# A change to a kernel

A Trainium2 kernel in Tile. Each change is traced through the code before it is run; then its result is given, and at the end why.

## The inputs

From the reference program:

~~~python
D_MODEL = 1024
BATCH = 1
SEQ = 512
DEPTH = 4
N_META = 16
N_MIXERS = 3
N_A = (DEPTH + 2) // 3
N_B = (DEPTH + 1) // 3
N_C = DEPTH // 3
DN_ALPHA = (2.0 * DEPTH) ** 0.25
DN_BETA = (8.0 * DEPTH) ** -0.25
LN_EPS = 1e-5
RMS_EPS = 1e-6
MLA_HEADS = 16
MLA_NOPE = 128
MLA_ROPE = 64
MLA_V = 128
MLA_Q_RANK = 256
MLA_KV_RANK = 128
MLA_IN = MLA_Q_RANK + MLA_KV_RANK + MLA_ROPE
ROPE_BASE = 10000.0
Q_BLOCK = 128
RW_HEAD = 64
RW_HEADS = D_MODEL // RW_HEAD
RW_DECAY_LORA = 64
RW_A_LORA = 64
RW_GATE_LORA = 160
RW_GN_EPS = 64e-5
LRU_WIDTH = 1280
LRU_BLOCKS = 5
LRU_BLOCK = LRU_WIDTH // LRU_BLOCKS
LRU_C = 8.0
LRU_CONV = 4
LRU_CONV_LEFT = 2
D_FF = 2816
FFN_CONV = 3
FFN_CONV_LEFT = 1
kernel_name = 'hybrid_mla_rwkv7_rglru_encoder'
~~~

The reference program's inputs, by name, type and shape:

~~~text
x: float32 [1, 512, 1024]
positions: int32 [1, 512]
meta_tokens: float32 [16, 1024]
ln_g: float32 [4, 2, 1024]
ln_b: float32 [4, 2, 1024]
ffn_w_in: float32 [4, 1024, 5632]
ffn_conv_w: float32 [4, 3, 2816]
ffn_conv_b: float32 [4, 2816]
ffn_w_out: float32 [4, 2816, 1024]
mla_w_in: float32 [2, 1024, 448]
mla_q_norm: float32 [2, 256]
mla_w_q_up: float32 [2, 256, 3072]
mla_kv_norm: float32 [2, 128]
mla_w_kv_up: float32 [2, 128, 16, 256]
mla_w_o: float32 [2, 2048, 1024]
rw_mu: float32 [1, 6, 1024]
rw_w_rkv: float32 [1, 3, 1024, 1024]
rw_w0: float32 [1, 2, 1024]
rw_w1: float32 [1, 2, 1024, 64]
rw_w2: float32 [1, 2, 64, 1024]
rw_a0: float32 [1, 2, 1024]
rw_a1: float32 [1, 2, 1024, 64]
rw_a2: float32 [1, 2, 64, 1024]
rw_g1: float32 [1, 1024, 160]
rw_g2: float32 [1, 160, 1024]
rw_k_k: float32 [1, 1024]
rw_k_a: float32 [1, 1024]
rw_r_k: float32 [1, 1024]
rw_gn_g: float32 [1, 1024]
rw_gn_b: float32 [1, 1024]
rw_w_o: float32 [1, 1024, 1024]
lru_w_in: float32 [1, 1024, 2560]
lru_conv_w: float32 [1, 4, 1280]
lru_conv_b: float32 [1, 1280]
lru_gate_w: float32 [1, 2, 2, 5, 256, 256]
lru_gate_b: float32 [1, 2, 2, 1280]
lru_lambda: float32 [1, 2, 1280]
lru_w_o: float32 [1, 1280, 1024]
~~~

## The kernel

This version passes the check below. Parts that the changes do not touch are left out, as marked.

~~~python
from contextlib import ExitStack
import numpy as np
import concourse.bass as bass
import concourse.tile as tile
from concourse import mybir
F32 = mybir.dt.float32
F32R = mybir.dt.float32r
I32 = mybir.dt.int32
AF = mybir.ActivationFunctionType
ALU = mybir.AluOpType
PSUM = bass.MemoryType.PSUM
DRAM = bass.MemoryType.DRAM
D = 1024
SEQ = 512
META = 16
T = META + SEQ
HT = T // 2
CT = HT // 3
KD = D // 128
DEPTH = 4
ALPHA = (2.0 * DEPTH) ** 0.25
# ... lines 22 to 26 left out
NW = SEQ // 64
LRU = 1280
KL = LRU // 128
# ... lines 30 to 59 left out
        self.at = {}
        self.n = 0
    def add(self, name, size):
        self.at[name] = (self.n, size // 128)
        self.n += size // 128
# ... lines 65 to 115 left out
        self.after = 650 + 4 * out.shape[0] * n / 360 if eng == "dma" else 0.0
class Eng:
    def __init__(self, key, engine):
        self.key, self.engine = key, engine
# ... lines 120 to 122 left out
class Streams:
# ... lines 124 to 127 left out
        self.free, self.seen, self.alias, self.slots, self.ends = {}, {}, {}, {}, set()
        self.warm, self.work, self.past, self.alone = None, 0.0, [(0.0, 0.0)], None
        self.count, self.streams, self.of = {}, [], {}
# ... lines 131 to 142 left out
    def add(self, name, gen, prio=0.0):
        self.streams.append([name, gen, prio, next(gen, None)])
# ... lines 145 to 151 left out
        self.of[id(t)] = (kind, lambda: t, t)
    def slot(self, kind, make):
        self.slots.setdefault(kind, []).append(make)
    def region(self, ap):
        key = self.alias.get(ap.tensor.name, ap.tensor.name)
        if str(ap.space).endswith(bass.MemoryType.DRAM):
            return key, 0, 1, ap.offset, ap.offset + sum(s * (n - 1) for s, n in ap.ap) + 1
        (ps, pn), free = ap.ap[0], ap.ap[1:]
# ... lines 160 to 163 left out
    def ready(self, op):
        t = 0.0
        for aps, write in ((op.outs, True), (op.ins, False)):
            for ap in aps:
                key, p0, p1, lo, hi = self.region(ap)
# ... lines 169 to 172 left out
    def emit(self, op, start):
# ... lines 174 to 179 left out
        for aps, write in ((op.ins, False), (op.outs, True)):
            for ap in aps:
                key, p0, p1, lo, hi = self.region(ap)
# ... lines 183 to 186 left out
    def step(self, s):
# ... lines 188 to 192 left out
        elif item[0] == "take":
            makes = self.slots[item[1]]
            if not makes:
                return False
            make = makes.pop(0)
# ... lines 198 to 200 left out
        elif item[0] == "give":
            kind, make, _ = self.of.pop(id(item[1]))
            self.slots[kind].append(make)
            self.send(s, None)
        elif item[0] == "alone":
# ... lines 206 to 209 left out
        elif item[0] == "mark":
            self.ends.add(item[1])
# ... lines 212 to 221 left out
    def did(self, end, work):
        self.past.append((end, work))
        self.work += work
        while self.past[0][0] < end - TICK:
            self.work -= self.past.pop(0)[1]
# ... lines 227 to 235 left out
    def run(self):
        while self.streams:
            moved = True
            while moved:
                moved = False
                for s in list(self.streams):
                    while s[3] is not None and not isinstance(s[3], Op) and self.step(s):
                        moved = True
                    if s[3] is None:
                        self.ends.add(s[0])
# ... lines 246 to 248 left out
            for s in self.streams:
                if isinstance(s[3], Op) and not (s[3].eng == "pe" and self.alone not in (None, s)):
                    r = self.ready(s[3])
                    ready.append((max(self.free.get(s[3].eng, 0.0), r), r, s))
# ... lines 253 to 255 left out
            first = min(ready, key=lambda x: x[:2])
            best = max((x for x in ready if x[2][3].eng == first[2][3].eng and x[0] <= first[0] + self.slack),
                       key=lambda x: (x[2][2], -x[1]))
            t, _, s = best
# ... lines 260 to 263 left out
class Kern:
    def __init__(self, ctx, tc, a):
# ... lines 266 to 268 left out
        pool = lambda name, bufs, **k: ctx.enter_context(tc.tile_pool(reuse_waits="tile", name=name, bufs=bufs, **k))
# ... lines 270 to 275 left out
        self.ident = self.const.tile([128, 128], F32, name="ident")
        nc.sync.dma_start(self.ident, a["ident"])
        self.ones = self.const.tile([128, 2], F32, name="ones")
        nc.vector.memset(self.ones, 1.0)
        self.h = self.act.tile([128, KD, T], F32, name="h")
    def psum(self, es, mm, sm, tmp=None):
        if tmp is not False:
# ... lines 283 to 288 stand in the diff
        self.xs = ExitStack()
        xp = self.xs.enter_context(self.tc.tile_pool(reuse_waits="tile", name="xp", bufs=1))
        self.xhi = xp.tile([128, KD, T], F32R, name="xhi")
        self.xlo = xp.tile([128, KD, T], F32R, name="xlo")
    def open_w(self):
        self.ws = ExitStack()
        self.wp = self.ws.enter_context(self.tc.tile_pool(reuse_waits="tile", name="wp", bufs=4))
# ... lines 296 to 301 stand in the diff
    def weights(self, src, cols):
        return self.weights_raw(src, cols)[1:]
    def weights_raw(self, src, cols):
        nc = self.nc
        raw = self.wp.tile([128, 1024], F32, name="wraw", tag="wraw", bufs=3)
        hi = self.wp.tile([128, 1024], F32R, name="whi", tag="whi")
        lo = self.wp.tile([128, 1024], F32R, name="wlo", tag="wlo")
        nc.sync.dma_start(raw[:, :cols], src)
        nc.scalar.copy(hi[:, :cols], raw[:, :cols])
        nc.vector.tensor_tensor(out=lo[:, :cols], in0=raw[:, :cols], in1=hi[:, :cols].bitcast(F32), op=ALU.subtract)
        return raw, hi, lo
    def split(self, hi, lo, src):
        nc = self.nc
        nc.scalar.copy(hi, src)
        nc.vector.tensor_tensor(out=lo, in0=src, in1=hi.bitcast(F32), op=ALU.subtract)
# ... lines 317 to 321 left out
    def lin(self, ps, pieces, x, halves):
        first, last = pieces[0][1], pieces[-1][1] + pieces[-1][2] - 1
        for w, k0, n in pieces:
# ... lines 325 to 332 stand in the diff
        return ap.rearrange("p (h t) -> p h t", h=2)
    def rsqrt(self, v, shape):
        nc = self.nc
        y = self.tiny.tile(shape, F32, name="rs_y", tag="rs_y")
        t = self.tiny.tile(shape, F32, name="rs_t", tag="rs_t")
        nc.vector.tensor_scalar(out=y.bitcast(I32), in0=v.bitcast(I32), scalar1=-0.5, scalar2=1597463007.0,
                                op0=ALU.mult, op1=ALU.add)
        for _ in range(3):
            nc.vector.tensor_tensor(out=t, in0=y, in1=y, op=ALU.mult)
# ... lines 342 to 349 stand in the diff
            zt = self.h[:, m, s]
# ... lines 351 to 368 stand in the diff
            self.lin(ps[m], w, x, (0, 1))
            for half in range(2):
                z(m, half)
        ws = {}
# ... lines 373 to 386 stand in the diff
                nc.tensor.matmul(st[:CT, 2 * c + q:2 * c + q + 1], lhsT=acc[:, q, c * CT:(c + 1) * CT],
                                 rhs=self.ones[:, :1], start=True, stop=True)
        m2 = self.tiny.tile([CT, 3, 2], F32, name="m2", tag="m2")
        nc.vector.tensor_scalar(out=m2, in0=st[:CT, 0:6].rearrange("p (c q) -> p c q", q=2), scalar1=1.0 / D,
                                scalar2=None, op0=ALU.mult)
# ... lines 392 to 429 stand in the diff
            nc.scalar.copy(hi[:, cut], x[:, cut])
            nc.vector.tensor_tensor(out=lo[:, cut], in0=x[:, cut], in1=hi[:, cut].bitcast(F32), op=ALU.subtract)
# ... lines 432 to 453 stand in the diff
            ts = [fp.tile([128, 3, K2, HT], F32R, name=n) for n in ("thi", "tlo")]
# ... lines 455 to 477 stand in the diff
                for k in range(K2):
                    self.mm3(ps, w, (slice(None), slice(k * 128, k * 128 + 128)), pairs[p], (slice(None), k), k == 0, k == K2 - 1)
                (c11, c12), (c21, c22) = L["c"]
                p1, u = L["u"]
                add = lambda out, x: nc.vector.tensor_tensor(out=out, in0=x, in1=ps, op=ALU.add)
                if p == 1:
                    nc.scalar.copy(p1, ps)
                elif p == 2:
# ... lines 486 to 508 stand in the diff
                    key = (i, kind)
                    for p in ORDER[2:] if key in head else ORDER:
                        L = product(key, p)
                    dst = L["t"]
                    live.pop(key)
                    for j in range(2):
                        f = 2 * i + j
                        if kind == 0:
# ... lines 517 to 523 stand in the diff
                                nc.vector.scalar_tensor_tensor(out=c, in0=gp[:, q:q + T], scalar=self.p(f"fc_w{l}{q}", f), in1=c,
                                                               op0=ALU.mult, op1=ALU.add)
                            nc.scalar.activation(out=c, in_=c, func=AF.Silu)
                            cs.append(c)
# ... lines 528 to 552 stand in the diff
        self.sin = self.const.tile([128, T], F32, name="sin")
        with self.tc.tile_pool(reuse_waits="tile", name="rope", bufs=1) as rp:
            col = rp.tile([128, 2], F32, name="rcol")
            nc.sync.dma_start(col, a["rope_cols"])
            pi = rp.tile([128, SEQ], I32, name="pi")
            nc.sync.dma_start(pi, a["pos"].to_broadcast([128, SEQ]))
            ang = rp.tile([128, T], F32, name="ang")
            nc.sync.dma_start(ang[:, :META], a["meta_pos"])
            nc.vector.tensor_copy(ang[:, META:], pi)
            nc.vector.tensor_scalar(out=ang[:, META:], in0=ang[:, META:], scalar1=float(META), scalar2=None, op0=ALU.add)
# ... lines 563 to 587 left out
    def mla(self, l, j):
        nc, a = self.nc, self.a
        x = (self.xhi, self.xlo)
        with ExitStack() as es, ExitStack() as e1:
            self.psum(e1, 3, 2, es)
            mp = es.enter_context(self.tc.tile_pool(reuse_waits="tile", name=f"mla{j}", bufs=1))
            ps, w = {}, {}
            for half in range(2):
                for m in range(3):
# ... lines 597 to 602 stand in the diff
            for m in range(3):
                nc.scalar.activation(out=self.two(sq[m]), in_=ps[m][:, :, :HT], func=AF.Square)
            nc.vector.tensor_tensor(out=sq[0], in0=sq[0], in1=sq[1], op=ALU.add)
            for m in range(3):
                g = self.p(f"mla_qn{j}", m) if m < 2 else self.p(f"mla_kvn{j}")
                nc.scalar.activation(out=self.two(t[m]), in_=ps[m][:, :, :HT], func=AF.Identity, scale=g)
            st = self.sm.tile([128, 512], F32, name="st", tag="st")
            for q in range(2):
                for c in range(6):
                    nc.tensor.matmul(st[:CT, 6 * q + c:6 * q + c + 1], lhsT=sq[2 * q][:, c * CT:(c + 1) * CT],
                                     rhs=self.ones[:, :1], start=True, stop=True)
            v = self.tiny.tile([CT, 2, 6], F32, name="v2", tag="v2")
            for q, n in ((0, Q_RANK), (1, KV_RANK)):
                nc.vector.tensor_scalar(out=v[:, q], in0=st[:CT, 6 * q:6 * q + 6], scalar1=1.0 / n, scalar2=RMS_EPS,
                                        op0=ALU.mult, op1=ALU.add)
            r = self.rsqrt(v, [CT, 2, 6])
            e1.close()
            with ExitStack() as e2:
# ... lines 621 to 627 stand in the diff
        pe, ve, ac, po, dq = sch.pe, sch.dve, sch.act, sch.pool, sch.dma
        take, give, wait, spawn, mark = sch.take, sch.give, sch.wait, sch.spawn, sch.mark
        pp = es.enter_context(tc.tile_pool(reuse_waits="tile", name=f"mlap{j}", bufs=1, space=PSUM))
        def tl(shape, name, dt=F32, tag=None, bufs=1):
            return mp.tile(shape, dt, name=name, tag=tag or name, bufs=bufs)
        def bank(name, n):
            return sch.named(pp.tile([128, n, 512], F32, name=name, tag=name), name, 1)
        for kind, n, banks in (("s", 2, 2), ("pj", 4, 1)):
            for q in range(n):
                sch.slot(kind, lambda name=f"{kind}{q}", banks=banks: bank(name, banks))
        def slots(kind, items):
            for x in items:
                sch.slot(kind, lambda x=x: x)
        slots("w", [(self.wp.tile([128, 1024], F32, name="wraw", tag="wraw", bufs=3), self.wp.tile([128, 1024], F32R, name="whi", tag="whi"),
                     self.wp.tile([128, 1024], F32R, name="wlo", tag="wlo")) for _ in range(2)])
        sch.taken("w", w3)
        slots("p", [(tl([128, T], "p", tag="p", bufs=4), tl([128, 4], f"pst{q}")) for q in range(4)])
        prem = [tl([96, GRP], f"prem{b}", F32R) for b in range(2)]
        slots("ph", [(tl([128, 4, GRP], f"ph{q}", F32R), tl([128, 4, GRP], f"pl{q}", F32R), prem[q]) for q in range(2)])
        slots("ol", [(tl([128, T], f"olhi{q}", F32R), tl([128, T], f"ollo{q}", F32R)) for q in range(2)])
        slots("uv", [(tl([128, 256], "uvr"), tl([128, 256], "uvhi", F32R), tl([128, 256], "uvlo", F32R))])
# ... lines 649 to 656 left out
        H = [slice(half * HT, (half + 1) * HT) for half in range(2)]
        A = slice(None)
# ... lines 659 to 667 left out
        def split(hi, lo, src):
            yield ac.copy(hi, src)
            yield ve.tensor_tensor(out=lo, in0=src, in1=hi.bitcast(F32), op=ALU.subtract)
        def scaled(hi, lo, src):
            yield ac.activation(out=hi, in_=src, func=AF.Copy, scale=SCALE)
            yield ve.scalar_tensor_tensor(out=lo, in0=src, scalar=SCALE, in1=hi.bitcast(F32), op0=ALU.mult, op1=ALU.subtract)
        def load(w, src, cols):
            yield dq.dma_start(w[0][:, :cols], src)
            yield from split(w[1][:, :cols], w[2][:, :cols], w[0][:, :cols])
        def mm3(o, w, ws, x, xs, start, stop):
            for i, (p, q) in enumerate(((0, 0), (0, 1), (1, 0))):
                yield pe.matmul(o, lhsT=w[p][ws], rhs=x[q][xs], start=start and i == 0, stop=stop and i == 2)
        def latents(q):
            for half, s in enumerate(H):
                bc = yield take("pj")
                for c in range(3):
                    yield pe.matmul(bc[:, 0, c * CT:(c + 1) * CT], lhsT=r[:, q, 3 * half + c:3 * half + c + 1].to_broadcast([CT, 128]),
                                    rhs=self.ident[:CT, :CT], start=True, stop=True)
                for m in ((2,) if q else (0, 1)):
                    yield ve.tensor_tensor(out=t[m][:, s], in0=t[m][:, s], in1=bc[:, 0, :HT], op=ALU.mult)
                    if q:
                        yield from split(ckv[0][:, s], ckv[1][:, s], t[m][:, s])
                    else:
                        yield from split(cq[0][:, m, s], cq[1][:, m, s], t[m][:, s])
                yield give(bc)
# ... lines 693 to 696 left out
        def keys():
            w = w3
            for s in H:
                ps = yield take("pj")
                for k in range(KD):
                    yield from mm3(ps[:, 0, :HT], w[1:], (A, slice(128 * k, 128 * k + 128)), (self.xhi, self.xlo), (A, k, s), k == 0, k == KD - 1)
# ... lines 703 to 708 left out
            yield ve.tensor_tensor(out=kb, in0=u[0:64], in1=ka[0:64].bitcast(F32), op=ALU.subtract)
        def tokens():
# ... lines 711 to 715 left out
            tp = yield take("pj")
            for kt in range(4):
                yield pe.transpose(tp[:, 0, kt * 128:(kt + 1) * 128], t[2][:, kt * 128:(kt + 1) * 128], self.ident)
# ... lines 719 to 791 left out
        def values(g):
# ... lines 793 to 823 left out
            while c < GRP:
# ... lines 825 to 828 left out
                yield from split(olat[hd][0][:, at:at + n], olat[hd][1][:, at:at + n], o[:, 0, c:c + n])
# ... lines 830 to 833 left out
        def head_out(hd):
# ... lines 835 to 842 left out
            for s in H:
                ps = yield take("pj")
                yield from mm3(ps[:, 0, :HT], uvs[hp][1:], (A, slice(128 * e, 128 * e + 128)), olat[hd], (A, s), True, True)
                yield from split(self.xhi[:, hd % 8, s], self.xlo[:, hd % 8, s], ps[:, 0, :HT])
                yield give(ps)
            yield give(olat.pop(hd))
            if e:
                yield give(uvs.pop(hp))
            if hd % 4 == 3 and hd < HEADS - 1:
                yield spawn(f"wo{hd // 4}", out(hd // 4), prio("w", (hd + 1) * T / GRP))
        def out(q):
            if q:
                yield wait(f"wo{q - 1}")
            for m in range(KD):
                w = yield take("w")
                yield from load(w, a["mla_o"][j, m, q // 2][:, 512 * (q % 2):512 * (q % 2) + 512], 512)
                for s in H:
                    ps = yield take("pj")
                    for k in range(4):
                        yield from mm3(ps[:, 0, :HT], w[1:], (A, slice(128 * k, 128 * k + 128)), (self.xhi, self.xlo),
                                       (A, 4 * (q % 2) + k, s), k == 0, k == 3)
                    yield ve.scalar_tensor_tensor(out=h[:, m, s], in0=h[:, m, s], scalar=1.0 if q else ALPHA, in1=ps[:, 0, :HT],
# ... lines 865 to 879 left out
    def rglru(self, l):
        nc, a = self.nc, self.a
        x = (self.xhi, self.xlo)
        with ExitStack() as es:
            self.psum(es, 3, 2)
            lp = es.enter_context(self.tc.tile_pool(reuse_waits="tile", name="lru", bufs=1))
            def big(name, bufs=1):
                return lp.tile([128, T], F32, name=name, tag=name, bufs=bufs)
# ... lines 888 to 890 left out
            e, s, s2, q = (lp.tile([128, n], F32, name=f"sp{i}") for i in range(4))
            sp = lp.tile([128, 2, n], F32, name="sp")
# ... lines 893 to 908 left out
            gb = lp.tile([128, 4 * KL], F32, name="gb")
            nc.vector.tensor_scalar(out=gb, in0=self.par[:, ob:ob + 4 * KL], scalar1=0.5, scalar2=None, op0=ALU.mult)
            yhi = lp.tile([128, KL, T], F32R, name="yhi")
            ylo = lp.tile([128, KL, T], F32R, name="ylo")
            head = [(0, 0), (0, 1), (1, 0)]
            got = {}
            def proj(key, halves=(0, 1)):
                if key not in got:
                    got[key] = (self.psum2(), self.weights(a["lru_in"][key[0], key[1]], 1024))
                ps, w = got[key]
# ... lines 919 to 926 stand in the diff
                    t = 2 * b + i
                    ps = got.pop((0, t))[0] if (0, t) in head else proj((0, t))
                    up = lp.tile([128, T + 3], F32, name="up", tag="up", bufs=2)
                    nc.gpsimd.memset(up[:, 0:2], 0.0)
# ... lines 931 to 938 left out
                    self.split(us[0][:, i], us[1][:, i], c)
                    u.append(c)
                gel = []
                for i in range(2):
                    t = 2 * b + i
                    ps = got.pop((1, t))[0] if (1, t) in head else proj((1, t))
# ... lines 945 to 952 left out
                    gel.append(g)
                hs = {}
                for d in range(2):
                    w = self.weights(a["lru_gate"][b, d], 1024)
                    for i in range(2):
                        t = 2 * b + i
                        th = []
                        for g in range(2):
                            ps = self.psum2()
                            for half in range(2):
                                for k in range(2):
                                    o = ((g * 2 + i) * 2 + k) * 128
                                    self.mm3(ps[:, half, :HT], w, (slice(None), slice(o, o + 128)), us,
                                             (slice(None), k, slice(half * HT, (half + 1) * HT)), k == 0, k == 1)
# ... lines 967 to 969 left out
                            th.append(v)
# ... lines 971 to 983 left out
                        sl = slice(None, None, -1) if d else slice(None)
# ... lines 985 to 987 left out
                        if d:
                            h0 = hs[i, 0]
                            nc.vector.tensor_tensor(out=h0, in0=h0, in1=hd, op=ALU.add)
                            nc.vector.scalar_tensor_tensor(out=h0, in0=h0, scalar=0.25, in1=gel[i], op0=ALU.mult, op1=ALU.mult)
# ... lines 992 to 1002 stand in the diff
            self.nc.sync.dma_start(saved, self.h)
            self.open_x()
            self.open_w()
            with ExitStack() as e1:
                self.psum(e1, 3, 2)
                hid = self.rwkv_in(e1, keep, rkv)
# ... lines 1009 to 1014 stand in the diff
                self.psum(e3, 3, 2)
# ... lines 1016 to 1022 stand in the diff
        s = rp.tile([128, KD, T], F32, name="sx")
        xf = rp.tile([128, KD, T], F32, name="xf")
        def mix(out, i, m):
            nc.vector.scalar_tensor_tensor(out=out, in0=s[:, m], scalar=self.p(f"rw_mu{i}", m), in1=h[:, m],
                                           op0=ALU.mult, op1=ALU.add)
        hid = {}
        for name, i, n in (("w", 1, 128), ("a", 4, 128), ("g", 5, 160)):
            w = rp.tile([128, KD * 160], F32, name="w1", tag="w1", bufs=2)
            nc.sync.dma_start(w[:, :KD * n], a[f"rw_{name}1"])
            for m in range(KD):
                if name == "w":
# ... lines 1034 to 1036 left out
                    nc.vector.scalar_tensor_tensor(out=s[:, m], in0=s[:, m], scalar=0.5, in1=h[:, m], op0=ALU.mult, op1=ALU.subtract)
                mix(xf[:, m], i, m)
            ps = [self.psum2() for _ in range((n + 127) // 128)]
# ... lines 1040 to 1045 left out
            for q in range(len(ps)):
# ... lines 1047 to 1052 left out
                if name != "g":
                    for d in range(2):
                        z = keep.tile([128, T], F32R, name=f"hid_{name}{d}")
                        o = slice(64 * d, 64 * d + 64)
                        nc.scalar.copy(z[o], t[o])
                        nc.vector.tensor_tensor(out=z[64 - 64 * d:128 - 64 * d], in0=t[o], in1=z[o].bitcast(F32), op=ALU.subtract)
                        hid[name, d] = z
                    continue
                nc.vector.tensor_scalar(out=t, in0=t, scalar1=0.5, scalar2=0.5, op0=ALU.mult, op1=ALU.add)
                if q == 0:
                    hid["g"] = [keep.tile([128, T], F32R, name=f"hid_g{e}") for e in range(2)]
                    self.split(hid["g"][0], hid["g"][1], t)
                else:
                    z = keep.tile([96, T], F32R, name="hid_gr")
                    nc.scalar.copy(z[0:32], t)
                    nc.vector.tensor_tensor(out=z[32:64], in0=t, in1=z[0:32].bitcast(F32), op=ALU.subtract)
                    nc.scalar.copy(z[64:96], t)
                    hid["gr"] = z
        other = [rp.tile([128, KD, T], F32R, name=n) for n in ("yhi", "ylo")]
        for n, i in ((0, 0), (1, 2), (2, 3)):
            x = other if n == 1 else (self.xhi, self.xlo)
            for m in range(KD):
                t = rp.tile([128, T], F32, name="xt", tag="xt", bufs=2)
                mix(t, i, m)
                self.split(x[0][:, m], x[1][:, m], t)
            for m in range(KD):
                ps, w = self.psum2(), self.weights(a["rw_rkv"][n, m], 1024)
                self.lin(ps, [(w, 0, KD)], x, (0, 1))
# ... lines 1081 to 1084 left out
    def rwkv_scan(self, es, hid, rkv, yall):
# ... lines 1086 to 1088 left out
        take, give, wait, spawn, mark, only = sch.take, sch.give, sch.wait, sch.spawn, sch.mark, sch.only
        cp = es.enter_context(tc.tile_pool(reuse_waits="tile", name="rwc", bufs=1))
        dp = es.enter_context(tc.tile_pool(name="rwdd", bufs=2, space=DRAM))
        pp = es.enter_context(tc.tile_pool(reuse_waits="tile", name="rwp", bufs=1, space=PSUM))
        def tl(shape, name, bufs=1, dt=F32):
            return sch.named(cp.tile(shape, dt, name=name, tag=name, bufs=bufs), name, bufs)
        def bank(name):
            return sch.named(pp.tile([128, 512], F32, name=name, tag=name), name, 1)
        for kind, n in (("ps", 3), ("ch", 2), ("rb", 1), ("yp", 1)):
            for j in range(n):
                sch.slot(kind, lambda name=f"{kind}{j}": bank(name))
        sch.slot("sq", lambda: tl([128, T], "sq"))
# ... lines 1101 to 1135 left out
        def split(hi, lo, src):
            yield ac.copy(hi, src)
            yield ve.tensor_tensor(out=lo, in0=src, in1=hi.bitcast(F32), op=ALU.subtract)
        def rsqrt(v, y):
            t = tl([CT, 6, 2], "rs_t", 2)
            yield ve.tensor_scalar(out=y.bitcast(I32), in0=v.bitcast(I32), scalar1=-0.5, scalar2=1597463007.0,
                                   op0=ALU.mult, op1=ALU.add)
            for _ in range(3):
                yield ve.tensor_tensor(out=t, in0=y, in1=y, op=ALU.mult)
                yield ve.scalar_tensor_tensor(out=t, in0=t, scalar=-0.5, in1=v, op0=ALU.mult, op1=ALU.mult)
                yield ve.scalar_tensor_tensor(out=y, in0=t, scalar=1.5, in1=y, op0=ALU.add, op1=ALU.mult)
        def over_norm(x, src, prep, after=None):
            st = yield take("ps")
# ... lines 1149 to 1156 left out
            for half in range(2):
                bc = yield take("ps")
# ... lines 1159 to 1164 left out
        def per_window(ps, lhsT, rhs, o=lambda e: E[e]):
# ... lines 1166 to 1169 left out
        def pair(hp, P):
            if hp >= 2:
                yield wait(f"bonus{hp - 2}")
            for n, name in ((2, "v"), (0, "r")):
                P[name] = tl([128, T], "in_" + name, 2)
                yield dq.dma_start(P[name], rkv[n, hp])
            if hp >= 2:
                yield wait(f"front{2 * hp - 3}")
            P["k"] = tl([128, T], "in_k", 2)
            yield dq.dma_start(P["k"], rkv[1, hp])
            yield spawn(f"values{hp}", values(hp, P), prio("values", 2 * hp))
            kk = P["kk"] = tl([128, T], "kkh", 2)
            yield ve.tensor_scalar(out=kk, in0=P["k"], scalar1=self.p("rw_k_k", hp), scalar2=None, op0=ALU.mult)
            sq = yield take("sq")
            yield ac.activation(out=sq, in_=kk, func=AF.Square)
            yield from over_norm(kk, sq, dict(scalar1=1e-24, scalar2=None, op0=ALU.max), dict(scalar1=0.5, scalar2=None, op0=ALU.mult))
            yield give(sq)
# ... lines 1187 to 1204 left out
        def stage_a(i, hp, d, P, U):
# ... lines 1206 to 1234 left out
            yield wait(f"pair{hp}", *([f"c{i - DEEP}"] if i >= DEEP else []))
# ... lines 1236 to 1337 left out
        def inverses(i, d, U):
# ... lines 1339 to 1348 left out
            dt, tmp = tl([66, 2, 16, 16], "dt", 2), tl([66, 16, 16], "dtmp")
# ... lines 1350 to 1413 left out
        def chain(i, hp, d, P, U):
# ... lines 1415 to 1420 left out
            for w in order[::-1] if d else order:
                last, more = w == NW, w != (0 if d else NW)
# ... lines 1423 to 1493 left out
        def post(hp, P):
# ... lines 1495 to 1502 left out
            sq = yield take("sq")
# ... lines 1504 to 1518 left out
        for hp in range(KD):
            P = {}
# ... lines 1521 to 1543 left out
def host(i):
# ... lines 1545 to 1551 left out
    for l in range(DEPTH):
# ... lines 1553 to 1560 left out
    out["ffn_out"] = np.stack([pack(i["ffn_w_out"][l], tiles(KD)) for l in range(DEPTH)])
    ins, qs, uvs, os_ = [], [], [], []
    for j in range(2):
# ... lines 1564 to 1566 left out
        ins.append(pack(i["mla_w_in"][j], tiles(3) + [np.concatenate([pe, pe])]))
# ... lines 1568 to 1572 left out
        qs.append(np.concatenate([nope[0::2], nope[1::2], rope, uk[0::2], uk[1::2]], 2))
        uvw = kv[:, :, 128:].transpose(1, 0, 2)
        uvs.append(np.concatenate([uvw[0::2], uvw[1::2]], 2))
        os_.append(pack(i["mla_w_o"][j], tiles(KD)).reshape(KD, 128, 2, 1024).transpose(0, 2, 1, 3))
    for name, v in (("mla_in", ins), ("mla_q", qs), ("mla_uv", uvs), ("mla_o", os_)):
# ... lines 1578 to 1594 left out
    out["rw_o"] = pack(i["rw_w_o"][0], tiles(KD))
# ... lines 1596 to 1600 left out
    same = np.arange(128)[None, :] // 64 == p // 64
# ... lines 1602 to 1616 left out
    out["meta_pos"] = np.tile(np.arange(META, dtype=np.float32), (128, 1))
# ... lines 1618 to 1622 left out
    out["ident"] = np.eye(128, dtype=np.float32)
    out["par"] = par
    return out
_NAMES = ["x", "par", "ident", "pos", "meta_pos", "rope_cols", "ffn_in", "ffn_out", "mla_in", "mla_q", "mla_uv", "mla_o",
          "rw_w1", "rw_a1", "rw_g1", "rw_rkv", "rw_2", "rw_o", "rw_const", "lru_in", "lru_gate", "lru_out"]
def emit(tc, a, out):
    with ExitStack() as ctx:
# ... lines 1630 to 1634 left out
        ctx.callback(k.close)
        k.split_h()
        for l in range(DEPTH):
            if l % 3 == 0:
                k.mla(l, l // 3)
            elif l % 3 == 1:
# ... lines 1641 to 1647 stand in the diff
    arrays = host(inputs)
    nc = _bacc.Bacc("TRN2", target_bir_lowering=False, num_devices=1)
    a, feed = {}, {}
    for name in _NAMES:
# ... lines 1652 to 1660 left out
~~~

## The check

Each version is built for the chip and then run in the instruction-level simulator with its race detector on. The run must end, and the outputs must be finite and agree with the reference within bounds. A version can fail by a data race, a semaphore race, a deadlock, NaN or inf, wrong values, a read of memory that it has not written, or a refusal by the build. The simulator fills memory that was never written with NaN and refuses most reads of bytes that still belong to an earlier tile. Tile gives a tile its slot at its first write; tiles of one tag take their slots in the order in which the code first writes them, while other ready work may be reordered; a deadlock over slots is found when the kernel is built.

## Change 1, to the kernel above

~~~diff
--- before.py
+++ after.py
@@ -283,6 +283,7 @@
             self.tmp = (tmp or es).enter_context(self.tc.tile_pool(reuse_waits="tile", name="tmp", bufs=2))
         self.mm = es.enter_context(self.tc.tile_pool(reuse_waits="tile", name="mm", bufs=mm, space=PSUM))
         self.sm = es.enter_context(self.tc.tile_pool(reuse_waits="tile", name="sm", bufs=sm, space=PSUM))
+        self.bank = None
         self.psum2 = lambda: self.mm.tile([128, 2, 512], F32, name="mm", tag="mm")
         self.st = lambda: self.sm.tile([128, 512], F32, name="st", tag="st")
     def open_x(self):
@@ -296,6 +297,14 @@
     def close(self):
         self.ws.close()
         self.xs.close()
+    def finish(self, out):
+        with ExitStack() as es:
+            self.psum(es, 3, 2)
+            self.late_stats()
+            self.late_apply()
+        for m in range(KD):
+            for t0, t1 in ((META, HT), (HT, T)):
+                self.nc.sync.dma_start(out[:, m, t0 - META:t1 - META], self.h[:, m, t0:t1])
     def p(self, name, i=0):
         o, n = self.pl.at[name]
         return self.par[:, o + i:o + i + 1]
@@ -325,8 +334,9 @@
             for j in range(n):
                 k = k0 + j
                 for half in halves:
+                    s = slice(half * HT, (half + 1) * HT)
                     self.mm3(self.half(ps, half), w, (slice(None), slice(j * 128, (j + 1) * 128)),
-                             x, (slice(None), k, slice(half * HT, (half + 1) * HT)), k == first, k == last)
+                             *((x(k), (slice(None), s)) if callable(x) else (x, (slice(None), k, s))), k == first, k == last)
     def half(self, ps, half):
         return ps[half][:, :HT] if isinstance(ps, list) else ps[:, half, :HT]
     def two(self, ap):
@@ -342,8 +352,10 @@
             nc.vector.scalar_tensor_tensor(out=t, in0=t, scalar=-0.5, in1=v, op0=ALU.mult, op1=ALU.mult)
             nc.vector.scalar_tensor_tensor(out=y, in0=t, scalar=1.5, in1=y, op0=ALU.add, op1=ALU.mult)
         return y
-    def residual_out(self, ln, pieces_of, x, last_out=None, alpha=ALPHA, split=True):
+    def residual_out(self, ln, pieces_of, x, alpha=ALPHA, split=True, tail=2):
         ps, acc = {}, {}
+        self.late = ExitStack()
+        lp = self.late.enter_context(self.tc.tile_pool(reuse_waits="tile", name="late", bufs=1, side="right"))
         def z(m, half):
             nc = self.nc
             s = slice(half * HT, (half + 1) * HT)
@@ -351,18 +363,17 @@
             nc.vector.scalar_tensor_tensor(out=zt, in0=zt, scalar=alpha, in1=self.half(ps[m], half),
                                            op0=ALU.mult, op1=ALU.add)
             e = nc.vector if m == KD - 1 else nc.gpsimd
+            e2 = nc.vector if m == KD - 1 or self.bank else nc.gpsimd
             if m == 0:
-                a = self.tmp.tile([128, 2, HT], F32, name="acc", tag="acc", bufs=2)
-                acc[half] = a
+                a = acc[half] = lp.tile([128, 2, HT], F32, name=f"acc{half}")
                 nc.gpsimd.tensor_copy(a[:, 0], zt)
                 nc.scalar.activation(out=a[:, 1], in_=zt, func=AF.Square)
             else:
                 a = acc[half]
-                sq = self.tmp.tile([128, HT], F32, name="sq", tag="sq", bufs=2)
+                sq = lp.tile([128, HT], F32, name="sq", tag="sq", bufs=2)
                 nc.scalar.activation(out=sq, in_=zt, func=AF.Square)
                 e.tensor_tensor(out=a[:, 0], in0=a[:, 0], in1=zt, op=ALU.add)
-                e.tensor_tensor(out=a[:, 1], in0=a[:, 1], in1=sq, op=ALU.add)
-        tail = 2
+                e2.tensor_tensor(out=a[:, 1], in0=a[:, 1], in1=sq, op=ALU.add)
         for m in range(KD - tail):
             ps[m] = self.psum2()
             w = pieces_of(m)
@@ -373,14 +384,24 @@
         for half in range(2):
             for m in range(KD - tail, KD):
                 if half == 0:
-                    ps[m] = self.psum2()
                     ws[m] = pieces_of(m)
+                if half == 0 or self.bank:
+                    ps[m] = [self.bank()] * 2 if self.bank else self.psum2()
                 self.lin(ps[m], ws[m], x, [half])
                 z(m, half)
-            self.ln_half(ln, half, acc[half], last_out, split)
-    def ln_half(self, ln, half, acc, last_out, split):
+                if half and m == KD - tail:
+                    r = self.ln_stats(acc[0])
+            if half == 0:
+                continue
+            self.ln_apply(ln, 0, r, split)
+        self.pending = ln, acc[1], split
+    def late_stats(self):
+        self.late_r = self.ln_stats(self.pending[1])
+    def late_apply(self):
+        self.ln_apply(self.pending[0], 1, self.late_r, self.pending[2])
+        self.late.close()
+    def ln_stats(self, acc):
         nc = self.nc
-        l, s_ = ln
         st = self.st()
         for c in range(3):
             for q in range(2):
@@ -392,38 +413,35 @@
         v = self.tiny.tile([CT, 3], F32, name="v", tag="v")
         nc.vector.tensor_tensor(out=v, in0=m2[:, :, 0], in1=m2[:, :, 0], op=ALU.mult)
         nc.vector.scalar_tensor_tensor(out=v, in0=m2[:, :, 1], scalar=LN_EPS, in1=v, op0=ALU.add, op1=ALU.subtract)
-        r = self.rsqrt(v, [CT, 3])
-        bc = self.st()
-        for c in range(3):
-            nc.tensor.matmul(bc[:, c * CT:(c + 1) * CT], lhsT=m2[:, c, 0:1].to_broadcast([CT, 128]),
-                             rhs=self.ident[:CT, :CT], start=True, stop=True)
-        bc2 = self.st()
-        for c in range(3):
-            nc.tensor.matmul(bc2[:, c * CT:(c + 1) * CT], lhsT=r[:, c:c + 1].to_broadcast([CT, 128]),
-                             rhs=self.ident[:CT, :CT], start=True, stop=True)
+        return m2, self.rsqrt(v, [CT, 3])
+    def ln_apply(self, ln, half, stats, split):
+        nc = self.nc
+        l, s_ = ln
+        m2, r = stats
+        bc, bc2 = self.st(), self.st()
+        for out, x in ((bc, m2[:, :, 0:1]), (bc2, r.unsqueeze(2))):
+            for c in range(3):
+                nc.tensor.matmul(out[:, c * CT:(c + 1) * CT], lhsT=x[:, c].to_broadcast([CT, 128]),
+                                 rhs=self.ident[:CT, :CT], start=True, stop=True)
         s = slice(half * HT, (half + 1) * HT)
         for m in range(KD):
             zt = self.h[:, m, s]
             g, b = self.p(f"ln_g{l}{s_}", m), self.p(f"ln_b{l}{s_}", m)
             nc.vector.tensor_tensor(out=zt, in0=zt, in1=bc[:, :HT], op=ALU.subtract)
             nc.vector.tensor_tensor(out=zt, in0=zt, in1=bc2[:, :HT], op=ALU.mult)
-            if split:
+            pair = split is True or split == "ffn" and not (half and m < KD // 2)
+            if pair:
                 nc.scalar.activation(out=self.xhi[:, m, s], in_=zt, func=AF.Identity, scale=g, bias=b)
             nc.scalar.activation(out=zt, in_=zt, func=AF.Identity, scale=g, bias=b)
-            if split:
-                nc.vector.tensor_tensor(out=self.xlo[:, m, s], in0=zt, in1=self.xhi[:, m, s].bitcast(F32),
-                                        op=ALU.subtract)
-            if last_out is not None:
-                t0 = max(half * HT, META)
-                nc.sync.dma_start(last_out[:, m, t0 - META:(half + 1) * HT - META], self.h[:, m, t0:(half + 1) * HT])
-    def products(self, src, n, sums):
+            if pair:
+                nc.gpsimd.tensor_tensor(out=self.xlo[:, m, s], in0=zt, in1=self.xhi[:, m, s].bitcast(F32), op=ALU.subtract)
+    def products(self, src, n, pool):
         nc = self.nc
         tl = lambda name, dt, bufs, pool=self.wp: pool.tile([128, 1024], dt, name=name, tag=name, bufs=bufs)[:, :2 * n].rearrange("p (j c) -> p j c", j=2)
         src = src.rearrange("p (i j c) -> p i j c", i=2, j=2)
-        a1, a2 = tl("wraw", F32, 3), tl("wraw", F32, 3)
+        a1, a2, s = tl("wraw", F32, 3), tl("wraw2", F32, 2, pool), tl("wsum", F32, 1, pool)
         nc.sync.dma_start(a1, src[:, 0])
         nc.sync.dma_start(a2, src[:, 1])
-        s, t = tl("wsum", F32, 2, sums), tl("wsum", F32, 2, sums)
         out = []
         def pair(x, cut=slice(0, 2)):
             hi, lo = tl("whi", F32R, 4), tl("wlo", F32R, 4)
@@ -432,22 +450,21 @@
             out.extend((hi[:, j], lo[:, j]) for j in range(2)[cut])
         pair(a1)
         e = nc.gpsimd
-        e.tensor_tensor(out=t[:, 0], in0=a2[:, 0], in1=a2[:, 1], op=ALU.add)
-        e.tensor_tensor(out=s[:, 0], in0=t[:, 0], in1=a1[:, 0], op=ALU.subtract)
-        e.tensor_tensor(out=s[:, 1], in0=a2[:, 0], in1=a1[:, 0], op=ALU.subtract)
+        e.tensor_tensor(out=s[:, 1], in0=a2[:, 0], in1=a2[:, 1], op=ALU.add)
+        e.tensor_tensor(out=s[:, 0], in0=s[:, 1], in1=a1[:, 0], op=ALU.subtract)
         pair(s)
-        e.tensor_tensor(out=t[:, 1], in0=a1[:, 1], in1=s[:, 0], op=ALU.subtract)
-        pair(t)
-        pair(a2, slice(1, 2))
+        e.tensor_tensor(out=a2[:, 0], in0=a2[:, 0], in1=a1[:, 0], op=ALU.subtract)
+        pair(a2)
+        e.tensor_tensor(out=a1[:, 1], in0=a1[:, 1], in1=s[:, 0], op=ALU.subtract)
+        pair(a1, slice(1, 2))
         return out
-    def ffn(self, l, last_out=None, split=True):
+    def ffn(self, l, split=True):
         nc, a = self.nc, self.a
         with ExitStack() as es:
-            self.tmp = es.enter_context(self.tc.tile_pool(reuse_waits="tile", name="tmp", bufs=2))
             banks = es.enter_context(self.tc.tile_pool(reuse_waits="tile", name="banks", bufs=8, space=PSUM))
-            bank = self.st = lambda: banks.tile([128, 512], F32, name="bank", tag="bank")
+            bank = self.st = self.bank = lambda: banks.tile([128, 512], F32, name="bank", tag="bank")
             self.psum2 = lambda: [bank(), bank()]
-            fp = es.enter_context(self.tc.tile_pool(reuse_waits="tile", name=f"ffn{l}", bufs=1))
+            fp = self.tmp = es.enter_context(self.tc.tile_pool(reuse_waits="tile", name=f"ffn{l}", bufs=1))
             K2 = KD // 2
             h = self.h.rearrange("p (i k) (j t) -> p i j k t", i=2, j=2)
             xq = [x.rearrange("p (i k) (j t) -> p i j k t", i=2, j=2) for x in (self.xhi, self.xlo)]
@@ -455,23 +472,15 @@
             pairs = {1: [q[:, 0, 0] for q in xq], 2: [q[:, 1, 0] for q in xq], 3: [q[:, 1, 1] for q in xq],
                      5: [q[:, 0, 1] for q in xq], 6: [t[:, 0] for t in ts], 7: [t[:, 1] for t in ts], 4: [t[:, 2] for t in ts]}
             pairs[4], b22 = [t[:, 2] for t in ts], pairs[3]
-            with ExitStack() as e0:
-                tp = e0.enter_context(self.tc.tile_pool(reuse_waits="tile", name="tt", bufs=1))
-                t1, t2, t3 = (tp.tile([128, K2, HT], F32, name=f"t{i}") for i in range(3))
-                for c in (slice(0, 2), slice(2, 4)):
-                    for out, in0, in1, p in ((t1, h[:, 0, 1], h[:, 0, 0], 5), (t2, h[:, 1, 1], t1, 6),
-                                             (t3, h[:, 0, 1], h[:, 1, 1], 7), (t1, h[:, 1, 0], t2, 4)):
-                        nc.vector.tensor_tensor(out=out[:, c], in0=in0[:, c], in1=in1[:, c], op=ALU.subtract)
-                        self.split(pairs[p][0][:, c], pairs[p][1][:, c], out[:, c])
-            ORDER = (1, 2, 6, 7, 5, 3, 4)
+            ORDER = (1, 2, 6, 5, 7, 4, 3)
             live = {}
             def product(key, p):
                 if key not in live:
                     live[key] = dict(w=self.products(a["ffn_in"][l, key[0] * 2 + key[1]], 512, fp))
                     L = live[key]
-                    L["t"] = [fp.tile([128, T + 2], F32, name="gp", tag="gp", bufs=4) for _ in range(2)]
+                    L["t"] = [fp.tile([128, T + 2], F32, name="gp", tag="gp", bufs=3) for _ in range(2)]
                     L["c"] = [[t[:, 1 + j * HT:1 + j * HT + HT] for j in range(2)] for t in L["t"]]
-                    L["u"] = [fp.tile([128, HT], F32, name="pu", tag="pu", bufs=4) for _ in range(2)]
+                    L["u"] = [fp.tile([128, HT], F32, name="pu", tag="pu", bufs=2) for _ in range(2)]
                 L = live[key]
                 ps = bank()[:, :HT]
                 w = L["w"][ORDER.index(p)]
@@ -486,23 +495,40 @@
                     add(c11, p1)
                 elif p == 6:
                     add(c12, p1)
+                elif p == 5:
+                    add(u, c12)
                 elif p == 7:
-                    add(u, c12)
-                elif p == 5:
+                    add(c21, c12)
                     add(c22, u)
-                    add(c12, c12)
-                elif p == 3:
-                    add(c12, c12)
+                elif p == 4:
+                    add(c21, c21)
                 else:
-                    add(c21, u)
+                    add(c12, u)
                 return L
-            NCH = (4, 4, 3)
-            ends = np.cumsum(NCH)
             head = [(0, 0), (0, 1)]
-            for key in head:
-                product(key, 1)
-                product(key, 2)
-            chunk = 0
+            for p in (1, 2):
+                for key in head:
+                    product(key, p)
+                self.late_stats() if p == 1 else self.late_apply()
+            tmp = [fp.tile([128, K2, HT], F32, name=f"t{i}", tag=n, bufs=6) for i, n in enumerate(("phi", "plo") * 2)]
+            for c in (slice(0, 2), slice(2, 4)):
+                for out, in0, in1, p in ((tmp[0], h[:, 0, 1], h[:, 0, 0], 5), (tmp[1], h[:, 1, 1], tmp[0], 6),
+                                         (tmp[2], h[:, 0, 1], h[:, 1, 1], 7), (tmp[3], h[:, 1, 0], tmp[1], 4)):
+                    nc.vector.tensor_tensor(out=out[:, c], in0=in0[:, c], in1=in1[:, c], op=ALU.subtract)
+                    self.split(pairs[p][0][:, c], pairs[p][1][:, c], out[:, c])
+            slots, queue = [], []
+            def out_job(m, ch, alpha):
+                ps, w = self.psum2(), pieces(m, ch)
+                for half in range(2):
+                    self.lin(ps, w, lambda k: operand(ch, k), [half])
+                    zt = self.h[:, m, half * HT:half * HT + HT]
+                    nc.vector.scalar_tensor_tensor(out=zt, in0=zt, scalar=alpha, in1=self.half(ps, half), op0=ALU.mult, op1=ALU.add)
+            def pieces(m, ch):
+                return [(self.weights(a["ffn_out"][l, m, :, 2 * c * 128:(2 * c + 2 * n) * 128], n * 256), 2 * (c - ch[0]), 2 * n)
+                        for c, n in [(ch[0], ch[1] - ch[0])]]
+            def operand(ch, k):
+                return [t[:, k % 2] for t in slots[ch[0] + k // 2]]
+            ends = [2, 5, 8, 11]
             for i in range(KF // 2):
                 cs = []
                 for kind in (0, 1):
@@ -517,7 +543,7 @@
                             gp = dst[j]
                             nc.gpsimd.memset(gp[:, 0:1], 0.0)
                             nc.gpsimd.memset(gp[:, T + 1:T + 2], 0.0)
-                            c = fp.tile([128, T], F32, name="cv", tag="cv", bufs=3)
+                            c = fp.tile([128, T], F32, name="cv", tag="cv", bufs=2)
                             nc.vector.tensor_scalar(out=c, in0=gp[:, 0:T], scalar1=self.p(f"fc_w{l}0", f),
                                                     scalar2=self.p(f"fc_b{l}", f), op0=ALU.mult, op1=ALU.add)
                             for q in (1, 2):
@@ -528,25 +554,18 @@
                         else:
                             c = cs[j]
                             nc.vector.tensor_tensor(out=c, in0=c, in1=dst[j][:, 1:T + 1], op=ALU.mult)
-                            if i == (ends[chunk - 1] if chunk else 0) and j == 0:
-                                phi, plo = (fp.tile([128, 2 * max(NCH), T], F32R, name=n, tag=n) for n in ("phi", "plo"))
-                            r = f - (2 * int(ends[chunk - 1]) if chunk else 0)
-                            self.split(phi[:, r], plo[:, r], c)
-                if i + 1 == ends[chunk]:
-                    k0, nk = 2 * (i + 1 - NCH[chunk]), 2 * NCH[chunk]
-                    def pieces(m, k0=k0, nk=nk):
-                        return [(self.weights(a["ffn_out"][l, m, :, k0 * 128:(k0 + nk) * 128], nk * 128), 0, nk)]
-                    alpha = 1.0 if chunk else ALPHA
-                    if chunk < len(NCH) - 1:
-                        for m in range(KD):
-                            ps, w = self.psum2(), pieces(m)
-                            for half in range(2):
-                                self.lin(ps, w, (phi, plo), [half])
-                                zt = self.h[:, m, half * HT:half * HT + HT]
-                                nc.vector.scalar_tensor_tensor(out=zt, in0=zt, scalar=alpha, in1=self.half(ps, half), op0=ALU.mult, op1=ALU.add)
-                    else:
-                        self.residual_out((l, 1), pieces, (phi, plo), last_out, alpha=alpha, split=split)
-                    chunk += 1
+                            if j == 0:
+                                slots.append([fp.tile([128, 2, T], F32R, name=n, tag=n, bufs=6) for n in ("phi", "plo")])
+                            self.split(slots[i][0][:, j], slots[i][1][:, j], c)
+                    if queue:
+                        queue.pop(0)()
+                if i + 1 in ends:
+                    for job in queue:
+                        job()
+                    ch = (([0] + ends)[ends.index(i + 1)], i + 1)
+                    alpha = 1.0 if ch[0] else ALPHA
+                    queue = [lambda m=m, ch=ch, alpha=alpha: out_job(m, ch, alpha) for m in range(KD)]
+            self.residual_out((l, 1), lambda m: pieces(m, ch), lambda k: operand(ch, k), alpha=1.0, split=split, tail=4)
     def rope_tables(self):
         nc, a = self.nc, self.a
         self.cos = self.const.tile([128, T], F32, name="cos")
@@ -597,6 +616,8 @@
                     if half == 0:
                         ps[m], w[m] = self.psum2(), self.weights(a["mla_in"][j, m], 1024)
                     self.lin(ps[m], [(w[m], 0, KD)], x, [half])
+                    if half == 0 and l and m != 1:
+                        self.late_apply() if m else self.late_stats()
             w3 = self.weights_raw(a["mla_in"][j, 3], 1024)
             t = [mp.tile([128, T], F32, name=f"c{m}", tag=tag) for m, tag in enumerate(("qnhi", "qnlo", "ckvn"))]
             sq = [mp.tile([128, T], F32, name=f"csq{m}", tag="p", bufs=4) for m in range(3)]
@@ -621,7 +642,7 @@
                 self.mla_attention(e2, mp, l, j, t, r, w3)
             with ExitStack() as e3:
                 self.psum(e3, 3, 2, False)
-                self.residual_out((l, 0), lambda m: [(self.weights(a["mla_o"][j, m, 1][:, 512:1024], 512), 4, 4)], x, alpha=1.0)
+                self.residual_out((l, 0), lambda m: [(self.weights(a["mla_o"][j, m, 1][:, 512:1024], 512), 4, 4)], x, alpha=1.0, split="ffn")
     def mla_attention(self, es, mp, l, j, t, r, w3):
         nc, a, tc, h = self.nc, self.a, self.tc, self.h
         sch = Streams(nc, SLACK_MLA)
@@ -919,8 +940,10 @@
                 self.lin(ps, [(w, 0, KD)], x, halves)
                 return ps
             for half in range(2):
-                for key in head:
+                for q, key in enumerate(head):
                     proj(key, [half])
+                    if half == 0 and q != 1:
+                        self.late_apply() if q else self.late_stats()
             for b in range(KL // 2):
                 u, us = [], [lp.tile([128, 2, T], F32R, name=nm, tag=nm, bufs=2) for nm in ("uhi", "ulo")]
                 for i in range(2):
@@ -992,11 +1015,15 @@
                             self.split(yhi[:, t], ylo[:, t], h0)
             def pieces(m):
                 return [(self.weights(a["lru_out"][m, :, k0 * 128:(k0 + 5) * 128], 640), k0, 5) for k0 in (0, 5)]
-            self.residual_out((l, 0), pieces, (yhi, ylo))
+            self.residual_out((l, 0), pieces, (yhi, ylo), split="ffn")
     def rwkv(self, l):
+        with ExitStack() as e0:
+            self.psum(e0, 3, 2)
+            self.late_stats()
+            self.late_apply()
         self.close()
-        with ExitStack() as es:
-            keep = es.enter_context(self.tc.tile_pool(reuse_waits="tile", name="rwk", bufs=1, side="right"))
+        with ExitStack() as es, ExitStack() as e4:
+            keep = e4.enter_context(self.tc.tile_pool(reuse_waits="tile", name="rwk", bufs=1, side="right"))
             dram = es.enter_context(self.tc.tile_pool(name="rwd", bufs=1, space=DRAM))
             rkv = dram.tile([3, KD, 128, T], F32, name="rkv")
             saved = dram.tile([128, KD, T], F32, name="saved")
@@ -1009,6 +1036,7 @@
             self.close()
             with ExitStack() as e2:
                 self.rwkv_scan(e2, hid, rkv, self.h)
+            e4.close()
             self.open_x()
             self.open_w()
             with ExitStack() as e3:
@@ -1016,7 +1044,7 @@
                 for m in range(KD):
                     self.split(self.xhi[:, m], self.xlo[:, m], self.h[:, m])
                     self.nc.sync.dma_start(self.h[:, m], saved[:, m])
-                self.residual_out((l, 0), lambda m: [(self.weights(self.a["rw_o"][m], 1024), 0, KD)], (self.xhi, self.xlo))
+                self.residual_out((l, 0), lambda m: [(self.weights(self.a["rw_o"][m], 1024), 0, KD)], (self.xhi, self.xlo), split="ffn")
     def rwkv_in(self, es, keep, rkv):
         nc, a, h = self.nc, self.a, self.h
         rp = es.enter_context(self.tc.tile_pool(reuse_waits="tile", name="rwi", bufs=1))
@@ -1641,7 +1669,8 @@
                 k.rwkv(l)
             else:
                 k.rglru(l)
-            k.ffn(l, out if l == DEPTH - 1 else None, split=l + 1 < DEPTH and (l + 1) % 3 != 1)
+            k.ffn(l, split=l + 1 < DEPTH and (l + 1) % 3 != 1)
+        k.finish(out)
 def kernel(**inputs):
     import concourse.bacc as _bacc
     from concourse.bass_utils import run_bass_kernel_spmd as _run
~~~

### Trace

1. The hunks in order.
 - `psum` sets `self.bank = None`; `finish` is new (pool `mm` 3x2 banks, `sm` 2 banks, output DMA).
 - `lin` accepts a callable `x`.
 - `residual_out` opens a right-side pool `late` (`acc0`, `acc1`, `sq` x2), gains `tail`, and defers half 1 to `late_stats`/`late_apply`. `ln_half` is split into `ln_stats` and `ln_apply`. `split="ffn"` omits some of xhi/xlo, and the xlo subtract moves to Pool.
 - `products` reorders its sums: tags `wraw`, `wraw2`, `wsum`, `whi`, `wlo`.
 - `ffn`: new ORDER, `gp` 3, `pu` 2, new head loop, temporaries in tags `phi`/`plo` with 6 slots, an output job queue, `cv` 2.
 - `mla`, `rglru` and `rwkv` call the late halves; `rwkv` gets `e4`.

2. `late` lifetime. `residual_out` opens it on the right, and `late_apply` closes it. For l=0, mla skips the call through `and l`. ffn(0) closes mla's pool and opens its own; rwkv closes that before `keep` opens on the right. `e4.close()` comes before rwkv's `residual_out` opens the next one. ffn(1), rglru, ffn(2), mla and ffn(3) alternate likewise, and `finish` closes the last. The right-side stack stays nested.

3. Do mla and rglru read half 1 before it is normalised? `self.lin(ps[m], ..., [half])` with half 0 reads columns 0:264. `late_apply` runs at m=2, half 0, and only writes columns 264:528; the half 1 matmuls follow it. The three `mm` tiles use 6 banks and `st` uses 2, with one stats tile and then two broadcast tiles. These orders are dependencies that Tile tracks.

4. Does `split="ffn"` leave an xhi region unwritten? It skips half 1 with m < 4, which is `q[:, 0, 1]`, that is `pairs[5]`. The temporaries loop writes that by `self.split(pairs[p][0]...)` with p=5 before product 5. `pairs[3]` is m >= 4, half 1, and is written by `ln_apply`. Closed. Pool's subtract has only SBUF operands, so the Trainium skill's PSUM page has no objection to it.

5. Are the Winograd sums still matched? Outputs of `products`, by index: a1[0], a1[1], s0, s1, a2[0], a2[1], a1[1]-s0. With ORDER (1,2,6,5,7,4,3), p6 gets s0; p5 gets s1 = a2_0+a2_1, the old t0; p7 gets a2_0-a1_0, the old s1; p4 gets a2_1; p3 gets a1_1-s0. The C side: c12 = U2 after 6, u = U2+P5, c21 = U2+P7, c22 = u+P7, c21 += P4, c12 = u+P3. These equal the old values.

6. Do the `phi` slots suffice at 6? The temporaries use two of each tag and are finished before i=0. `ends` is 2, 5, 8, 11. Jobs for slots 0,1 run at two per i over i=2..4, with the remaining two at the end of i=4; the most live then is slots 0..4, five. Jobs for 2..4 end at i=7, with 2..7 live, six. Jobs for 5..7 end at i=10, with 5..10 live, six. The next first write, slots[8] at i=8, comes after the jobs that release 2..4. The temporaries' 4*264*4 = 4224 bytes match [2,528] floats. This holds.

7. Final `residual_out` with tail=4: `ws[4..7]` hold four `whi` and four `wlo` tiles, exactly four slots, with one piece of 768 columns each. In half 0, m=4..7 take one bank each; in half 1 they take new ones. Each bank is released after its z. `ln_stats(acc[0])` takes one bank. No cycle here.

8. Head loop, with the weight slots. The new code is `for p in (1, 2): for key in head: product(key, p)`. The first call, (0,0) with p=1, runs `products`, which calls `pair` four times: `hi, lo = tl("whi", F32R, 4), tl("wlo", F32R, 4)`. So tiles W1 (a1), W2 (s), W3 (a2) and W4 (a1 second half) are made in `self.wp`, and the tag has four slots. W1 holds both j=0 and j=1, the weights of p=1 and p=2. The matmuls of (0,0) p=1 go into bank tile B1.

9. Second call: (0,1) with p=1. `key not in live`, so `products` runs again and makes W5..W8. W5 is the weight of this p=1, and its matmuls write bank tile B2. Which slot can W5 take? W2, W3 and W4 must be first written before W5, since they share its tag, so all four slots are occupied. W2 is read by (0,0) p=6 and p=5, W3 by p=7 and p=4, W4 by p=3; all come much later, in the i=0 loop. W1 is read by (0,0) p=1 and by (0,0) p=2. The latter is now written after (0,1) p=1.

10. Could the scheduler pull (0,0) p=2 forward, as it may reorder ready work? Its operands are ready: W1 and half 0 of x, `pairs[2]`. Its output is a further tile of tag `bank`: `ps = bank()[:, :HT]`. The bank sequence in code order is B1 for (0,0) p=1, B2 for (0,1) p=1, B3 for `ln_stats`' `st`, B4 for (0,0) p=2, B5 for (0,1) p=2. Tiles of one tag are first written in code order, so B4 may not be written before B2. B2's first write is a matmul that reads W5. W5 waits for a slot, and the earliest release is W1's, which waits for the p=2 matmuls into B4. The cycle is W5 -> release of W1 -> B4 -> B2 -> W5. Eight banks do not help, because the block is order, not bank count.

11. Did the earlier order have the cycle? It ran (0,0) p=1, p=2, then (0,1) p=1, p=2. W1 was fully read before B2 of the second key, so W5 took its slot. W6 waited for W5, released after both products of its pair, which need no W6. The old order was thus acyclic, and the changed nesting creates the wait. `wlo` has the same four slots.

12. Is an escape possible through a slot freed elsewhere? Earlier users of `whi` in mla's `residual_out` only occupy slots and release them before; they add none. `wp` is opened with bufs=4 and both calls name 4. `late_stats` comes after both p=1 calls and touches neither tile.

13. Weighing: steps 2 to 7 close. The head loop of the first ffn needs a fifth `whi` slot before the product that would release one, on any schedule that keeps tag order. The forecast is that the build finds a slot deadlock there, before any simulation.

Verdict before the run: it deadlocks (chance of passing: 7 in 100).

### Result

The version deadlocked.

~~~text
DeadlockException: Deadlock detected!
Tile whi_4924 (needed by I-4926, InstTensorCopy from kernel.py::448) is waiting for a slot of tag 'whi' (without tag= or offset=, a tile's tag is its name) of pool 'wp' (bufs=4); all of that tag's slots are held by whi_4881, whi_4887, whi_4892, whi_4897.
Tile wraw2_5390 (needed by I-5393, InstDMACopy from kernel.py::444) is waiting for a slot of tag 'wraw2' (without tag= or offset=, a tile's tag is its name) of pool 'ffn0' (bufs=2); all of that tag's slots are held by wraw2_4920, wraw2_5248.
Tile wsum_5249 (needed by I-5256, InstTensorTensor from kernel.py::453) is waiting for a slot of tag 'wsum' (without tag= or offset=, a tile's tag is its name) of pool 'ffn0' (bufs=1); all of that tag's slots are held by wsum_4921.
Tile wraw_5525 (needed by I-5528, InstDMACopy from kernel.py::443) is waiting for a slot of tag 'wraw' (without tag= or offset=, a tile's tag is its name) of pool 'wp' (bufs=3); all of that tag's slots are held by wraw_4919, wraw_5247, wraw_5389.
If the tiles on a line above must be live at the same time, raise bufs= for their tag or give some of them another tag.
  line 1685, in kernel: with tile.TileContext(nc) as tc:
~~~

## Trying a fix

Steps 8 to 11 found this. `whi_4924` is the first `whi` tile of key (0,1); its holders `whi_4881`, `whi_4887`, `whi_4892` and `whi_4897` are the four of key (0,0). `wraw2_5390`, `wsum_5249` and `wraw_5525` wait further down the same queue.

~~~diff
--- before.py
+++ after.py
@@ -507,8 +507,8 @@
                 return L
             head = [(0, 0), (0, 1)]
-            for p in (1, 2):
-                for key in head:
+            for q, key in enumerate(head):
+                for p in (1, 2):
                     product(key, p)
-                self.late_stats() if p == 1 else self.late_apply()
+                self.late_apply() if q else self.late_stats()
             tmp = [fp.tile([128, K2, HT], F32, name=f"t{i}", tag=n, bufs=6) for i, n in enumerate(("phi", "plo") * 2)]
             for c in (slice(0, 2), slice(2, 4)):
~~~

Both products that read the first `whi`/`wlo` pair now precede the second key's bank tiles, so that pair is released for it. Products 1 and 2 read only half 0, so the late calls may stay between them. The live maxima stay at three `gp` and two `pu` tiles, and no buffer grows. The main risk is a fault that the deadlock hid. Chance of passing: 85 in 100.

The patched version passed the check.

The tiles `wraw2_5390`, `wsum_5249` and `wraw_5525` are not in one queue with the copy into `whi_4924`: the message shows two DMA copies and a tensor-tensor instruction, which belong to later `products` calls and wait behind the first block. The pass confirms that issuing products 1 and 2 of one key before the next key asks for tiles removes the deadlock, and that no later fault stops this version; the patched version was not run on a chip. The patch cures the fault and keeps both late calls, with two products before each. It gives up only the alternation of the two keys. A fifth slot for `whi` and `wlo` is another place to mend; it was not run, and its fit in SBUF rests on left-out lines.

## Why change 1 failed

The deciding rule is given with the check: tiles of one tag are first written in code order. It holds (0, 0) p=2 behind the first write of the `bank` tile of (0, 1) p=1, although p=2 is the read that would free a weight slot. Before the change, `product(key, 1)` and `product(key, 2)` stood together for each key, so the first pair was fully read before the second key asked for one.

On a chip. The build stops while the instructions are being ordered, so no program exists and nothing reaches a chip.

The trace in hindsight. The forecast was right. Step 10 decided it, with the chain "W5 -> release of W1 -> B4 -> B2 -> W5", on the count of readers in step 9. The four holders in the message bear out the slot count of steps 8 and 9 and the place in `ffn0`. The patched version keeps the sums, the six `phi` slots and the `tail=4` order that steps 5 to 7 closed, so those doubts are settled for the check. Step 11 had reasoned that the old order, with both products of one key first, is free of the circle, and the pass agrees.

To carry over. When a change interleaves items that take tiles of one tag, count the tiles of that tag that still have reads to come when the next item asks for one. Then check whether the read that would free a slot writes a tile of another tag that must follow the blocked item's tile.
